# A change to a kernel

A Trainium2 kernel in raw Bass. Each change is traced through the code before it is run; then its result is given, and at the end why.

## The inputs

From the reference program:

~~~python
D_MODEL = 1024
BATCH = 1
SEQ = 512
DEPTH = 1
FOURIER_GROUPS = 4
FOURIER_WIDTH = D_MODEL // 2
FOURIER_GROUP_DIM = FOURIER_WIDTH // FOURIER_GROUPS
MLA_HEADS = 8
QK_NOPE_DIM = 64
QK_ROPE_DIM = 32
V_HEAD_DIM = (D_MODEL // 2) // MLA_HEADS
Q_LORA_RANK = 384
KV_LORA_RANK = 256
Q_BLOCK = 128
ROPE_THETA = 10000.0
D_FF = 2816
NORM_EPS = 1e-6
N_ADA = 9
W_IN_COLS = FOURIER_WIDTH + Q_LORA_RANK + KV_LORA_RANK + QK_ROPE_DIM + 2 * D_MODEL
SPLIT_1 = FOURIER_WIDTH
SPLIT_2 = SPLIT_1 + Q_LORA_RANK
SPLIT_3 = SPLIT_2 + KV_LORA_RANK
SPLIT_4 = SPLIT_3 + QK_ROPE_DIM
HEAD_DIM = 64
NSA_HEADS = 8
NSA_KV = 2
DSA_HEADS = 8
IDX_HEADS = 4
IDX_DIM = 64
CMP_LEN = 32
CMP_STRIDE = 16
CMP_HIDDEN = 2 * HEAD_DIM
SLC_LEN = 64
SLC_TOPN = 16
WIN = 512
DSA_TOPK = 256
D_FF_2 = 4 * D_MODEL
D_MIX = (NSA_HEADS + DSA_HEADS) * HEAD_DIM
EPS = 1e-6
SLC_Q_BLOCK = 16
NEG = -1e30
NSA_COLS = [NSA_HEADS * HEAD_DIM] + [NSA_KV * HEAD_DIM] * 6 + [NSA_HEADS * 3]
D_IN = sum(IN_COLS)
def setup_inputs(seed=0):
    out = dict(first_inputs(seed))
    for name, value in second_inputs(seed + 1).items():
        if name != "x":
            out[name + "_2"] = value
    return out
def setup_inputs(seed=0):
    import zlib
    import numpy as np
    out = dict(_drawn_inputs(seed))
    spreads = {}
    factors = {'ada_b': 4.127,
     'ffn1_norm': 8.0,
     'mix_norm': 8.0,
     'q_norm': 8.0,
     'w_q_up': 8.0,
     'kv_norm': 8.0,
     'w_kv_up': 4.817,
     'w_mla_out': 4.517,
     'ffn2_norm': 8.0,
     'b_ada_2': 3.469,
     'g_pre_mix_2': 4.467,
     'g_post_mix_2': 8.0,
     'g_pre_ffn_2': 8.0,
     'g_post_ffn_2': 8.0,
     'cmp_pe_k_2': 8.0,
     'cmp_pe_v_2': 56.514,
     'cmp_w1_k_2': 3.105,
     'cmp_w2_k_2': 3.165}
    for name, (base, spread) in spreads.items():
        noise = np.random.default_rng([zlib.crc32(name.encode()), seed]).standard_normal(out[name].shape)
        drawn = base * np.exp(spread * noise) if base else spread * noise
        out[name] = __import__('jax').numpy.asarray(drawn.astype(out[name].dtype))
    for name, factor in factors.items():
        out[name] = (out[name] * factor).astype(out[name].dtype)
    return out
~~~

## The kernel

This version passes the check below. Parts that the changes do not touch are left out, as marked.

~~~python
from contextlib import ExitStack
import numpy as np
import concourse.bass as bass
from concourse import mybir
F32 = mybir.dt.float32
F32R = mybir.dt.float32r
I32 = mybir.dt.int32
ALU = mybir.AluOpType
ACT = mybir.ActivationFunctionType
AX = mybir.AxisListType.X
P = 128
D = 1024
T = 512
NC = D // P
NQ = T // P
# ... lines 16 to 20 left out
NSA_HEADS, NSA_KV, HD = 8, 2, 64
IDX_HEADS = 4
CMP_LEN, CMP_STRIDE = 32, 16
N_CMP = (T - CMP_LEN) // CMP_STRIDE + 1
TOPK = min(256, T // 4)
NEG = -1e30
TAKEN = -3e38
EPS = 1e-6
START = 3
SLOT = 2048
# ... lines 31 to 35 left out
I2 = dict(qn=0, kc=512, vc=640, ks=768, vs=896, kw=1024, vw=1152, gl=1280, qd=1304, kd=1816, vd=1880,
# ... lines 37 to 43 left out
W_FO = W_DFT_S + 2
W_QUP = W_FO + 2
W_KVUP = W_QUP + 2
W_GATE = W_KVUP + 1
W_MLA = W_GATE + 8
# ... lines 49 to 56 stand in the diff
ADA_STEPS = ADA_1 + 6 * D // 256
ADA_STEPS_1 = 38
START_STEPS = (0, 4, 1, 5, 2, 6, 3, 7)
ADA_START = len(START_STEPS)
ROWS = ADA_START // 2
K_ID, K_R64, K_R96, K_CAUSAL, K_CADD, K_CMUL, K_FREQ = 0, 128, 256, 352, 864, 992, 1120
K_COLS = 1122
V_FFN1, V_MIX, V_FFN2, V_FINAL, V_QN, V_KVN, V_ADA1 = 0, 8, 16, 24, 32, 35, 37
V_ADA2, V_PREMIX, V_POSTMIX, V_PREFFN, V_POSTFFN = 128, 176, 184, 192, 200
V_PE = 256
# ... lines 67 to 80 left out
    for qc in range(NQ):
# ... lines 82 to 95 left out
def build(nc, a, out):
# ... lines 97 to 99 left out
    def place(name, shape, dt=F32, at=None):
        n = 4 * int(np.prod(shape[1:]))
        if at is None:
            at = used[0]
            used[0] += -(-n // 32) * 32
        return nc.alloc_sbuf_tensor_at(name, shape, dt, offset=at)
    def sem(name):
        return ctx.enter_context(nc.semaphore(name))
    raw = place("raw", [P, 2, SLOT])
    w_hi = place("w_hi", [P, 2, SLOT], F32R)
    w_lo = place("w_lo", [P, 2, SLOT], F32R)
    xT = place("xT", [P, NC, T])
    h_hi = place("h_hi", [P, NC, T], F32R)
    h_lo = place("h_lo", [P, NC, T], F32R)
    tt = place("tt", [P, 2, T])
# ... lines 115 to 119 left out
    kst = place("kst", [P, K_COLS])
    vec = place("vec", [P, 320])
# ... lines 122 to 128 left out
    def at(kb):
        assert arena + kb * KB <= end, kb
        return int(arena + kb * KB)
# ... lines 132 to 161 left out
    qn = place("qn", [P, 4, T], at=at(0))
    ks = place("ks", [P, T], at=at(8))
    kw = place("kw", [P, T], at=at(12))
    qd = place("qd", [P, 4, T], at=at(16))
    kd = place("kd", [P, T], at=at(24))
    v2 = place("v2", [P, NQ, 320], at=at(26))
    score = place("score", [P, 1152], at=at(31))
    ptc = place("ptc", [P, NSA_KV, T], at=at(36))
# ... lines 170 to 186 stand in the diff
    vc = place("vc", [P, T + CMP_STRIDE], at=at(78.0625))
    qi = place("qi", [P, 2, T], at=at(80.125))
    ki = place("ki", [P, T], at=at(84.125))
    relu = place("relu", [P, 2, T], at=at(86.125))
# ... lines 191 to 197 left out
    ps = ctx.enter_context(nc.psum_tensor("ps", [P, 8, 512], F32))
    B_ADA, B_NORM, B_NORM2 = 4, 5, 6
    id_in, row_summed, row_ready = sem("id_in"), sem("row_summed"), sem("row_ready")
    c_in = sem("c_in")
    start_in = [sem(f"start_in{q}") for q in range(ADA_START)]
    raw_in = [sem("raw_in0"), sem("raw_in1")]
    hi_done = sem("hi_done")
    split_done = sem("split_done")
    tile_used = sem("tile_used")
    x_in = [sem(f"x_in{j}") for j in range(4)]
    kst_in, vec_in, pos_in, w2_in = sem("kst_in"), sem("vec_in"), sem("pos_in"), sem("w2_in")
    set_up = sem("set_up")
    x_tr, vec_tr, vec_ready, c_ready = sem("x_tr"), sem("vec_tr"), sem("vec_ready"), sem("c_ready")
    ada_in = [sem("ada_in0"), sem("ada_in1")]
    ada_summed, ada_mm, mod_read = sem("ada_summed"), sem("ada_mm"), sem("mod_read")
    dve_step = sem("dve_step")
    x_ready, y_ready = sem("x_ready"), sem("y_ready")
    n_sq, n_acc, n_sum, n_std, n_rb = (sem(f"norm_{s}") for s in ("sq", "acc", "sum", "std", "rb"))
    l_sq, l_acc, l_sum, l_std, l_rb = (sem(f"lat_{s}") for s in ("sq", "acc", "sum", "std", "rb"))
    h_t, h_hi_done, h_lo_done = sem("h_t"), sem("h_hi_done"), sem("h_lo_done")
    l_t, l_hi_done, l_lo_done = sem("l_t"), sem("l_hi_done"), sem("l_lo_done")
    ffn = [{s: sem(f"ffn{i}_{s}") for s in ("silu", "hid")} for i in (1, 2)]
    f3 = {s: sem(f"ffn3_{s}") for s in ("relu", "sq", "hid")}
    win_mm, win_hi, win_free = sem("win_mm"), sem("win_hi"), sem("win_free")
    ang, sin_done = sem("ang"), sem("sin_done")
    rp_mm, rp_raw, rp_rot, rp_out = sem("rp_mm"), sem("rp_raw"), sem("rp_rot"), sem("rp_out")
    kv_mm, kv_ev, kr_copied = sem("kv_mm"), sem("kv_ev"), sem("kr_copied")
    at_s, at_nm, at_exp, at_tr, at_ev, at_pv, at_o, at_sum, at_pt = (sem(f"at_{s}") for s in ("s", "nm", "exp", "tr", "ev", "pv", "o", "sum", "pt"))
    o_hi_done, o_lo_done = sem("o_hi_done"), sem("o_lo_done")
    gate_mm, gate_done, yb_mm, yb_read, yb_sum, yb_hi, yb_lo = (
        sem(s) for s in ("gate_mm", "gate_done", "yb_mm", "yb_read", "yb_sum", "yb_hi", "yb_lo"))
    wo_mm = sem("wo_mm")
    nat_mm, nat_sig, nat_ev = sem("nat_mm"), sem("nat_sig"), sem("nat_ev")
# ... lines 231 to 237 stand in the diff
    wo2_mm = sem("wo2_mm")
    ident = kst[:, K_ID:K_ID + P]
    DIRECT = (4, 6)
    ON_DVE = NC - 2
# ... lines 242 to 248 left out
    def w2d(w):
        return w.rearrange("o (k p) m -> p (o k) m", p=P)
    def tile_plan():
        t = {}
        w_in, w_in2 = w2d(a["w_in"]), w2d(a["w_in_2"])
        def whole(src):
            return [(src, 0, src.shape[2], 0)], src.shape[1], src.shape[2]
        for j, (c0, n) in enumerate(((IN_Q, 256), (IN_Q + 256, 256), (IN_KV + P, P + ROPE_1), (0, 256), (256, 256))):
# ... lines 257 to 266 left out
        for j in range(4):
            t[W_OUT + j] = whole(w2d(a["w_out"])[:, :, 256 * j:256 * j + 256])
            t[W_OUT2 + j] = whole(w2d(a["w_out_2"])[:, :, 256 * j:256 * j + 256])
        def parts(*names):
            loads, c = [], 0
            for name, n in names:
                first = I2[name] if isinstance(name, str) else I2[name[0]] + name[1]
                loads.append((w_in2[:, :, first:first + n], c, n, 0))
                c += n
            return loads, NC, c
        t[W_IN2] = parts(("qi", 256))
        t[W_IN2 + 1] = parts(("kd", HD), ("kd", HD), ("ki", HD), ("ki", HD))
        t[W_IN2 + 2] = parts(("vs", 128), ("vw", 128))
        t[W_IN2 + 3] = parts(("gl", 24), ("vd", 64), ("wi", 4))
        for j in range(2):
# ... lines 282 to 294 stand in the diff
    arrived = {}
    for n in range(N_TILES):
        loads_before[n % 2] += len(plan[n][0]) if n in plan else 1
        arrived[n] = 16 * loads_before[n % 2]
    def slot(t, n, kc, cols):
        return t[:, n % 2, 0:kc * cols].rearrange("p (k c) -> p k c", c=cols)
    def ffn_tiles(i):
        w = (W_FFN1, W_FFN2)[i]
        gate_w, up_w, down_w = (w2d(a[f"ffn{i + 1}_w_{s}"]) for s in ("gate", "up", "down"))
# ... lines 304 to 309 left out
    def signal(ins, s, i, per, tiles=1):
        ins.then_inc(tile_used, tiles) if i % per == per - 1 else ins.then_inc(s, 1)
    def wait_product(eng, s, i, per, n0, tiles=1, before=0):
        if i % per == per - 1:
            eng.wait_ge(tile_used, n0 + (i // per + 1) * tiles)
# ... lines 315 to 321 stand in the diff
        else:
            eng.wait_ge(rp_mm, 6 + sum(1 - last for _, last in ROT2[:i + 1]))
    @block.sync
    def _(sp):
        sp.dma_start(kst[:, 0:P], a["kst"][:, 0:P]).then_inc(id_in, 16)
        x_rows = a["x"].rearrange("o (c p) d -> p (o c) d", p=P)
        for j in range(4):
            c = slice(2 * P * j, 2 * P * j + 2 * P)
# ... lines 330 to 340 left out
        def load_tile(n):
            loads, kc, cols = plan[n]
            sp.wait_ge(split_done, n - 1)
            for src, c0, m, p0 in loads:
                sp.dma_start(slot(raw, n, kc, cols)[p0:p0 + src.shape[0], :, c0:c0 + m], src).then_inc(raw_in[n % 2], 16)
        def load_gu(n0, i, w, it0, u, first=False):
            if not first:
                sp.wait_ge(split_done, n0 + 2 * i + u - 1)
            src = w[:, :, bass.ds((i + it0) * 256, 256)]
            sp.dma_start(slot(raw, n0 + u, NC, 256), src).then_inc(raw_in[(n0 + u) % 2], 16)
# ... lines 351 to 354 left out
        for i in range(2):
            halves, gate_w, up_w, down_w = ffn_tiles(i)
            for half, (n0, it0, iters) in enumerate(halves):
# ... lines 358 to 381 left out
                kc = iters
# ... lines 383 to 399 left out
        for half in range(2):
            n0 = W_FFN3 + 16 * half
            with sp.Fori(0, 4) as it:
                for u in range(2):
                    sp.wait_ge(split_done, it * 2 + (n0 + u - 1))
                    src = up_w[:, :, bass.ds(it * 512 + (2048 * half + 256 * u), 256)]
# ... lines 406 to 415 left out
    def _(pool):
        def split(n, kc, cols, i=0, per=0, first=False, rows=P):
            size = kc * cols
            src, hi, lo = (t[0:rows, n % 2, 0:size] for t in (raw, w_hi, w_lo))
# ... lines 420 to 447 left out
        for half in range(2):
# ... lines 449 to 458 left out
    def half_of(t, h, c=None):
        r = HD * (h % 2)
        return t[r:r + HD] if c is None else t[r:r + HD, c]
# ... lines 462 to 485 left out
    ATT = [dict(units=mla_units(), t0=0, u0=0, c0=0, o=o_nat1, p=p1, small=small1),
           dict(units=block2_units(), t0=4 * MLA_HEADS, u0=MLA_HEADS, c0=4, o=o_nat2, p=p2, small=small2)]
    B_S, B_T, B_O, B_PAIR = (0, 1, 2), (3, 5), (6, 7), 4
# ... lines 489 to 496 left out
        return sum(x["last"] and x["h"] % 2 == 1 for x in units[:u + 1])
    @block.tensor
    def _(pe):
        def mm3(o, wh, wl, xh, xl, start, stop):
# ... lines 501 to 509 stand in the diff
        def pair_of_groups(banks, n, h_ready, first_done=None):
            wh, wl = slot(w_hi, n, NC, 256), slot(w_lo, n, NC, 256)
            for k in range(NC):
                pe.wait_ge(h_lo_done, h_ready + k + 1)
                for m in range(2):
                    c = slice(P * m, P * m + P)
                    last = mm3(ps[:, banks[m]], wh[:, k, c], wl[:, k, c], h_hi[:, k], h_lo[:, k], k == 0, k == NC - 1)
                    if first_done is not None and k == NC - 1 and m == 0:
# ... lines 518 to 566 left out
        def start_columns(pair):
            if pair:
                pe.wait_ge(mod_read, pair)
            for q, ready in ((0, row_ready), (1, ada_summed)):
                pe.wait_ge(ready, pair + 1)
                rows = slice(0, (1, P)[q])
# ... lines 573 to 577 left out
        def first_gates(pair):
            wh, wl = slot(w_hi, 0, NC, 256), slot(w_lo, 0, NC, 256)
# ... lines 580 to 596 left out
        def gate_up(i, half, it, tiles=(0, 1)):
# ... lines 598 to 609 left out
        def run_ffn(i):
            f = ffn[i]
            halves = ffn_tiles(i)[0]
            for half, (n0, it0, iters) in enumerate(halves):
# ... lines 614 to 616 left out
                first = i == 0 and half == 0
# ... lines 618 to 623 left out
                with pe.Fori(0, 2) as jj:
                    for jo in range(2):
                        pe.wait_ge(x_ready, jj * 4 + (x0 + 2 * jo - 2))
                        for u in range(2):
# ... lines 628 to 630 left out
                            for m in range(2):
                                last = group(ps[:, 2 * jo + m], n, iters, 256, P * m, P, g_hi, g_lo,
                                             k0=iters * u, start=u == 0, stop=u == 1)
# ... lines 634 to 662 left out
        for gr in range(4):
# ... lines 664 to 687 left out
        for j in range(2):
            n = W_FO + j
            pe.wait_ge(split_done, n + 1)
            wh, wl = slot(w_hi, n, 4, 512), slot(w_lo, n, 4, 512)
# ... lines 692 to 812 left out
        wh, wl = slot(w_hi, W_OUT, NC, 256), slot(w_lo, W_OUT, NC, 256)
        for k in range(NC):
            pe.wait_ge(yb_lo, k + 1)
            for i in range(2):
                c = slice(P * i, P * i + P)
                last = mm3(ps[:, i], wh[:, k, c], wl[:, k, c], h_hi[:, k], h_lo[:, k], k == 0, k == NC - 1)
                if k == NC - 1:
                    signal(last, wo_mm, i, 2)
        for i in range(2, 8):
# ... lines 822 to 825 left out
            signal(group(ps[:, i % 4], n, NC, 256, P * (i % 2), P, h_hi, h_lo), wo_mm, i, 2)
# ... lines 827 to 830 left out
        R64 = kst[:, K_R64:K_R64 + P]
        pend = [None]
        r = [0]
        def flush():
# ... lines 835 to 844 stand in the diff
        def next_tile(n):
            pe.wait_ge(split_done, n + 1)
        n = W_IN2
        next_tile(n)
        pe.wait_ge(rp_raw, 9)
        signal(pair_of_groups((1, 0), n, 24, rp_mm), rp_mm, 1, 2)
        rot(9, R64, P, rp_raw2)
        pend[0], r[0] = 1, 2
        n = W_IN2 + 1
        next_tile(n)
        for c in range(2):
            proj(n, c)
        flush()
        next_tile(W_IN2 + 3)
# ... lines 859 to 868 left out
        pe.wait_ge(rp_out, 9 + 4)
        pe.wait_ge(nat_ev, 4)
        for j in range(12):
# ... lines 872 to 875 left out
            pe.matmul(ps[:, 6 + j % 2, 0:w], half_of(qi, h, h // 2)[:, P * qc:P * qc + P], half_of(ki, h)[:, 0:w],
                      start=True, stop=True).then_inc(ix_mm, 1)
        for j in range(2):
            next_tile(W_IN2 + 4 + j)
            for c in range(2):
                proj(W_IN2 + 4 + j, c)
            n = W_IN2 + 6
        next_tile(n)
        proj(n, 0)
# ... lines 885 to 941 stand in the diff
        attention(ATT[1])
        pe.wait_ge(o_lo_done, 12)
        for i in range(8):
            n = W_OUT2 + i // 2
            if i % 2 == 0:
                next_tile(n)
            if i >= 4:
                pe.wait_ge(y_ready, i - 3)
            signal(group(ps[:, i % 4], n, NC, 256, P * (i % 2), P, h_hi, h_lo), wo2_mm, i, 2)
        norm_sum(5)
        norm_sum(6)
        for half in range(2):
            n0 = W_FFN3 + 16 * half
            with pe.Fori(0, 4) as it:
                for u in range(2):
# ... lines 957 to 960 left out
                    pair_of_groups((2 * u, 2 * u + 1), n0 + u, 32).then_inc(tile_used, 1)
            pe.wait_ge(f3["relu"], 16 * half + 16 + START)
            n1 = n0 + 8
            with pe.Fori(0, 2) as jj:
                for jo in range(2):
                    pe.wait_ge(y_ready, jj * 4 + (8 * half + 8 + 2 * jo - 2))
                    for u in range(2):
# ... lines 968 to 970 left out
                        for m in range(2):
                            last = group(ps[:, 2 * jo + m], n, NC, 256, P * m, P, g_hi, g_lo,
                                         k0=8 * u, start=u == 0, stop=u == 1)
# ... lines 974 to 1000 left out
    def _(act):
        def rows(v, lo, n, r, c=0):
            src = v.rearrange("o (m p) -> (o m) p", p=P) if len(v.shape) == 2 else v.rearrange("(m p) -> m p", p=P)
# ... lines 1004 to 1086 left out
        def attention(att, oh):
            units, t0, u0, p, small = (att[k] for k in ("units", "t0", "u0", "p", "small"))
            steps = 4 * len(units)
            def exps(t):
# ... lines 1091 to 1095 left out
                src = ps[:, B_S[t % 3], 0:w] if x["mask"] is None else p[:, t % 3, 0:w]
# ... lines 1097 to 1124 left out
        for i in range(8):
            act.wait_ge(yb_sum, i + 1)
            act.copy(h_hi[:, i], tt[:, i % 2]).then_inc(yb_hi, 1)
# ... lines 1128 to 1130 left out
        act.dma_start(pos2[:], a["positions_2"].broadcast_to([P, T])).then_inc(pos_in, 16)
# ... lines 1132 to 1137 left out
        def raw_copy(i):
            wait_rot2(act, i)
            act.wait_ge(rp_out, 9 + i - 1)
            act.copy(rp_raw2[:, (9 + i) % 2], ps[:, (9 + i) % 2]).then_inc(rp_raw, 1)
        for i in range(4):
            raw_copy(i)
        for c in range(NQ):
            wait_product(act, nat_mm, c, NQ, W_IN2 + 2, tiles=2)
            act.activation(gsig[:, c, :], ps[:, 6 + c % 2, 256:280], ACT.Sigmoid).then_inc(nat_sig, 1)
        for j in range(12):
            act.wait_ge(ix_mm, j + 1)
            if j >= 2:
                act.wait_ge(ix_acc, j - 1)
            w = P * (2 + j // 4)
            act.activation(relu[:, j % 2, 0:w], ps[:, 6 + j % 2, 0:w], ACT.Relu).then_inc(ix_relu, 1)
        for i in range(4, 9):
# ... lines 1154 to 1184 stand in the diff
        norm_squares(act, 6, x_ready, X_ATT, xT)
        norm_root(act, 6)
        mod_high(act, 4, 72 + 24)
        for half in range(2):
            n0 = W_FFN3 + 16 * half
            with act.Fori(0, 4) as it:
                for j in range(4):
                    u, m = j // 2, j % 2
                    act.wait_ge(tile_used, it * 2 + (n0 + u + 1))
# ... lines 1194 to 1197 left out
        for m in range(NC):
            act.wait_ge(out_tr, m + 1)
            act.copy(o_nat[:, :, P * m:P * m + P], ps[:, m % 4].rearrange("p (c d) -> p c d", c=NQ)).then_inc(out_ev, 1)
    @block.vector
    def _(dve):
        count = [0]
        def step(ins):
            count[0] = count[0] + 1
            ins.then_inc(dve_step, 1)
            dve.wait_ge(dve_step, count[0])
# ... lines 1208 to 1247 left out
        def weighted_sum(dst, w, c):
            step(dve.tensor_scalar(dst, w[:, 0], cT[:, c, 0:1], None, ALU.mult))
            for j in range(1, NC):
                ins = dve.scalar_tensor_tensor(dst, w[:, j], cT[:, c, j:j + 1], dst, ALU.mult, ALU.add)
# ... lines 1252 to 1264 left out
        for lo, hi in ((0, 109), (128, 208), (256, 320)):
            ins = dve.tensor_copy(vec[:, lo:hi], ps[:, B_NORM2, lo:hi])
# ... lines 1267 to 1361 left out
        for j in range(8):
            g = 10 + j
            dve.wait_ge(win_hi, 4 + j + 1)
            sp2, gr = j % 2, j // 2
# ... lines 1366 to 1439 left out
        def attention(att, oh, ol, between=None):
            units, t0, u0, p, small = (att[k] for k in ("units", "t0", "u0", "p", "small"))
            steps = 4 * len(units)
            def maxima(t):
# ... lines 1444 to 1453 left out
                    step(dve.tensor_tensor_reduce(out=p[:, t % 3, 0:w], in0=s, in1=x["mask"](qc), scale=1.0, scalar=-3e38,
                                                  op0=ALU.add, op1=ALU.max, accum_out=mx))
                dve.tensor_scalar(small[:, 8 + t % 8:9 + t % 8], mx, -x["scale"], None, ALU.mult).then_inc(at_nm, 1)
            def normalised(u):
# ... lines 1458 to 1463 left out
                src = ps[:, B_O[u % 2]].rearrange("p (q d) -> p q d", q=NQ)[:, :, x["at"]:x["at"] + HD]
                rs_all = rs.unsqueeze(2).broadcast_to([P, NQ, HD])
                dst = att["o"][:, :, x["col"]:x["col"] + HD]
                if not x["added"]:
                    dve.tensor_tensor(dst, src, rs_all, ALU.mult).then_inc(at_o, 1)
                else:
# ... lines 1470 to 1472 left out
                    dve.tensor_tensor(new, src, rs_all, ALU.mult).then_inc(at_o, 1)
                    dve.wait_ge(at_o, u0 + u + 1)
                    dve.tensor_tensor(dst, dst, new, ALU.add).then_inc(at_sum, 1)
            def out_low(u):
                pair = finished_pair(att, u)
                if pair is not None:
                    dve.wait_ge(o_hi_done, att["c0"] + pair + 1)
                    dve.tensor_tensor(ol[:, pair], ps[:, B_PAIR], oh[:, pair].bitcast(F32),
                                      ALU.subtract).then_inc(o_lo_done, 1)
            for t in range(steps + 10):
                if t < steps:
                    maxima(t)
                if t % 4 == 0 and 0 <= t // 4 - 2 < len(units):
                    normalised(t // 4 - 2)
                if t % 4 == 1:
                    out_low(t // 4 - 3)
                if between and t % 3 == 2:
                    between(1)
        dve.wait_ge(rp_out, 9)
        dve.wait_ge(l_hi_done, 5)
        attention(ATT[0], o_hi, o_lo)
        for m in range(NC):
            dve.wait_ge(gate_done, m + 1)
            step(dve.tensor_tensor(ya[:, m], ya[:, m], gate[:, m], ALU.mult))
        for m in range(NC + 1):
            if m < NC:
                wait_product(dve, yb_mm, m, 4, W_MLA)
                dve.wait_ge(gate_done, 16)
                dve.tensor_tensor(gate[:, m], ps[:, m % 4], gate[:, 8 + m], ALU.mult).then_inc(yb_read, 1)
# ... lines 1502 to 1504 left out
                dve.tensor_tensor(tt[:, m % 2], gate[:, m], ya[:, m], ALU.add).then_inc(yb_sum, 1)
            if m >= 1:
# ... lines 1507 to 1509 left out
                dve.tensor_tensor(h_lo[:, k], tt[:, k % 2], h_hi[:, k].bitcast(F32), ALU.subtract).then_inc(yb_lo, 1)
        def mix_out(m):
            wait_product(dve, wo_mm, m, 2, W_OUT)
            dve.scalar_tensor_tensor(xT[:, m], ps[:, m % 4], column(mod, 40 + m), xT[:, m],
                                     ALU.mult, ALU.add).then_inc(x_ready, 1)
# ... lines 1515 to 1524 left out
        def final_norm(m):
            dve.scalar_tensor_tensor(xT[:, m], xT[:, m], column(vec, V_FINAL + m), rb[:],
                                     ALU.mult, ALU.mult).then_inc(x_ready, 1)
# ... lines 1528 to 1532 left out
        def rotate2(i, dst):
            rotate(9 + i, P, rp_raw2, tab2, dst)
        rotate2(0, qi[:, 0])
        rotate2(1, qi[:, 1])
        rotate2(2, kd[:])
        rotate2(3, ki[:])
        for t in (kc, vc):
# ... lines 1540 to 1548 stand in the diff
            step(dve.tensor_copy(v2[:, c, 0:256], ps[:, b, 0:256]))
            step(dve.tensor_copy(v2[:, c, 256:320], ps[:, b, 280:344]))
            dve.tensor_scalar(wsc[:, c, :], ps[:, b, 344:348], IDX_HEADS ** -0.5 * 64 ** -0.5, None, ALU.mult).then_inc(nat_ev, 1)
        dve.wait_ge(nat_ev, NQ)
        for j in range(12):
# ... lines 1554 to 1557 left out
            if h == 0:
                dve.tensor_scalar(s, relu[:, j % 2, 0:w], wsc[:, qc, 0:1], None, ALU.mult).then_inc(ix_acc, 1)
            else:
                dve.wait_ge(ix_acc, j)
                dve.scalar_tensor_tensor(s, relu[:, j % 2, 0:w], wsc[:, qc, h:h + 1], s, ALU.mult, ALU.add).then_inc(ix_acc, 1)
            if h == 3:
                dve.wait_ge(ix_acc, j + 1)
                step(dve.tensor_tensor(s, s, causal_mask(qc), ALU.add))
        ROUNDS = TOPK // 8
# ... lines 1567 to 1574 stand in the diff
        selected = [0]
        def select(rounds):
# ... lines 1577 to 1661 stand in the diff
        def out2(m):
            wait_product(dve, wo2_mm, m, 2, W_OUT2)
            dve.tensor_copy(y2[:, m], ps[:, m % 4]).then_inc(y_ready, 1)
        def add_normed(factor, first):
            def chunk(m):
                if m:
                    dve.wait_ge(x_ready, first + m)
                step(dve.scalar_tensor_tensor(tt[:, m % 2], y2[:, m], column(fac, factor + m), rb[:], ALU.mult, ALU.mult))
                dve.tensor_tensor(xT[:, m], xT[:, m], tt[:, m % 2], ALU.add).then_inc(x_ready, 1)
# ... lines 1671 to 1677 left out
        for half in range(2):
            n0 = W_FFN3 + 16 * half
            start = count[0]
            with dve.Fori(0, 4) as it:
                count[0] = it * 4 + start
                for j in range(4):
# ... lines 1684 to 1686 left out
                    dve.tensor_tensor(tt[:, j % 2], sg3[:, j], sg3[:, j], ALU.mult).then_inc(f3["sq"], 1)
# ... lines 1688 to 1724 left out
~~~

## The check

Each version is built for the chip and then run in the instruction-level simulator with its race detector on. The run must end, and the outputs must be finite and agree with the reference within bounds. A version can fail by a data race, a semaphore race, a deadlock, NaN or inf, wrong values, a read of memory that it has not written, or a refusal by the build. The simulator fills memory that was never written with NaN and refuses most reads of bytes that still belong to an earlier tile.

## Change 1, to the kernel above

~~~diff
--- before.py
+++ after.py
@@ -49,8 +49,9 @@
 W_OUT = W_MLA + 2
 W_FFN2 = W_OUT + 4
 W_IN2 = W_FFN2 + FFN_TILES
-W_CMP = W_IN2 + 10
-W_OUT2 = W_CMP + 4
+W_CMP = W_IN2 + 8
+W_QD = W_CMP + 2
+W_OUT2 = W_QD + 2
 W_FFN3 = W_OUT2 + 4
 N_TILES = W_FFN3 + 32
 ADA_1 = 9 * D // 256
@@ -170,17 +171,18 @@
     p2 = place("p2", [P, 3, T], at=at(40))
     o_nat2 = place("o_nat2", [P, NQ, D], at=at(46))
     v_diag = place("v_diag", [P, NSA_KV, 4, HD], at=at(86.5))
-    blk_hi = place("blk_hi", [P, CMP_LEN, NSA_KV, 32], F32R, at=at(46))
-    blk_lo = place("blk_lo", [P, CMP_LEN, NSA_KV, 32], F32R, at=at(54))
+    blk_hi = place("blk_hi", [P, 2, CMP_LEN // 2, NSA_KV * 32], F32R, at=at(46))
+    blk_lo = place("blk_lo", [P, 2, CMP_LEN // 2, NSA_KV * 32], F32R, at=at(54))
+    blk_sum = place("blk_sum", [P, CMP_LEN // 2, NSA_KV * 32], at=at(40))
     gsig = place("gsig", [P, NQ, 24], at=at(62))
     wsc = place("wsc", [P, NQ, 4], at=at(62.5))
     kcmp = place("kcmp", [P, 64], at=at(62.75))
     w2sb = place("w2sb", [P, 3, 64], at=at(63.5))
     hid_k = place("hid_k", [P, 2, 32], at=at(64.25))
     hid_v = place("hid_v", [P, 2, 4, 32], at=at(64.5))
-    cs = place("cs", [P, 2, 256], at=at(65.5))
+    cs = place("cs", [P, 2, 512], at=at(40))
     hid_nat = place("hid_nat", [HD, 2, P], at=at(65.5))
-    c8 = place("c8", [P, 4, 8], at=at(67.5))
+    c8 = place("c8", [P, 7, 16], at=at(67.5))
     tab2 = place("tab2", [P, 2, T], at=at(68))
     rp_raw2 = place("rp_raw2", [P, 2, T], at=at(72))
     kc = place("kc", [P, T + CMP_STRIDE], at=at(76))
@@ -231,7 +233,7 @@
     ix_mm, ix_relu, ix_acc = sem("ix_mm"), sem("ix_relu"), sem("ix_acc")
     vc_ev, blk_t, blk_hi_done, blk_lo_done = sem("vc_ev"), sem("blk_t"), sem("blk_hi_done"), sem("blk_lo_done")
     cm_o, cm_o_ev = sem("cmp_o"), sem("cmp_o_ev")
-    cm_hid, cm_hid_ev, blk_clear = sem("cm_hid"), sem("cm_hid_ev"), sem("blk_clear")
+    cm_hid, cm_hid_ev = sem("cm_hid"), sem("cm_hid_ev")
     cm_gelu, cm_kv, cm_kv_ev = sem("cm_gelu"), sem("cm_kv"), sem("cm_kv_ev")
     cm_s, cm_sub, cm_exp, cm_p, cm_tr, cm_ev = (sem(f"cmp_{s}") for s in ("s", "sub", "exp", "p", "tr", "ev"))
     out_tr, out_ev, out_done = sem("out_tr"), sem("out_ev"), sem("out_done")
@@ -282,13 +284,10 @@
             t[W_IN2 + 4 + j] = parts(*((("qn", HD * h), HD) for h in (2 * j, 2 * j + 4, 2 * j + 1, 2 * j + 5)))
         t[W_IN2 + 6] = whole(w_in2[:, :, I2["kc"]:I2["kc"] + 256])
         t[W_IN2 + 7] = parts(("ks", P), ("kw", P))
-        t[W_IN2 + 8] = whole(w_in2[:, :, I2["qd"]:I2["qd"] + 256])
-        t[W_IN2 + 9] = whole(w_in2[:, :, I2["qd"] + 256:I2["qd"] + 512])
+        for j in range(2):
+            t[W_QD + j] = whole(w_in2[:, :, I2["qd"] + 256 * j:I2["qd"] + 256 * j + 256])
         for j, name in enumerate(("cmp_w1_k_2", "cmp_w1_v_2")):
-            src = a[name].rearrange("o (l d) j -> d (o l) j", d=HD)
-            for u in range(2):
-                part = src[:, 16 * u:16 * u + 16, :]
-                t[W_CMP + 2 * j + u] = [(part, 0, P, 0), (part, 0, P, HD)], 16, P
+            t[W_CMP + j] = whole(w2d(a[name]))
         return t
     plan = tile_plan()
     loads_before = [0, 0]
@@ -315,7 +314,7 @@
         else:
             eng.wait_ge(s, before + i // per * (per - 1) + i % per + 1)
     ROT2 = [(W_IN2 + j, c) for j in (0, 1, 4, 5) for c in (0, 1)] + [(W_IN2 + 6, 0)]
-    ROT2 += [(W_IN2 + j, c) for j in (7, 8, 9) for c in (0, 1)]
+    ROT2 += [(n, c) for n in (W_IN2 + 7, W_QD, W_QD + 1) for c in (0, 1)]
     def wait_rot2(eng, i):
         if ROT2[i][1]:
             eng.wait_ge(tile_used, ROT2[i][0] + 1)
@@ -501,9 +500,11 @@
             pe.matmul(o, wh, xh, start=start, stop=False)
             pe.matmul(o, wh, xl, start=False, stop=False)
             return pe.matmul(o, wl, xh, start=False, stop=stop)
-        def group(o, n, kc, cols, c0, m, xh, xl, k0=0, start=True, stop=True):
+        def group(o, n, kc, cols, c0, m, xh, xl, k0=0, start=True, stop=True, middle=None):
             wh, wl = slot(w_hi, n, kc, cols), slot(w_lo, n, kc, cols)
             for k in range(kc):
+                if middle is not None and k == kc // 2:
+                    middle()
                 last = mm3(o, wh[:, k, c0:c0 + m], wl[:, k, c0:c0 + m], xh[:, k0 + k], xl[:, k0 + k],
                            start and k == 0, stop and k == kc - 1)
             return last
@@ -835,10 +836,10 @@
             if pend[0] is not None:
                 rot(9 + pend[0], R64, P, rp_raw2)
                 pend[0] = None
-        def proj(n, half):
+        def proj(n, half, middle=None):
             i = 9 + r[0]
             pe.wait_ge(rp_raw, i - 1)
-            signal(group(ps[:, i % 2], n, NC, 256, P * half, P, h_hi, h_lo), rp_mm, half, 2)
+            signal(group(ps[:, i % 2], n, NC, 256, P * half, P, h_hi, h_lo, middle=middle), rp_mm, half, 2)
             flush()
             pend[0] = r[0]
             r[0] += 1
@@ -885,57 +886,62 @@
         flush()
         pe.wait_ge(ix_relu, 11)
         group(ps[:, 6], n, NC, 256, P, P, h_hi, h_lo).then_inc(tile_used, 1)
-        for j in range(3):
-            next_tile(W_IN2 + 7 + j)
-            for c in range(2):
-                proj(W_IN2 + 7 + j, c)
+        next_tile(W_IN2 + 7)
+        for c in range(2):
+            proj(W_IN2 + 7, c)
         flush()
+        pe.wait_ge(vc_ev, 1)
         for j in range(2):
             pe.wait_ge(blk_lo_done, j + 1)
-            pe.wait_ge(vc_ev, 1)
-            for u in range(2):
-                n = W_CMP + 2 * j + u
-                next_tile(n)
-                wh, wl = slot(w_hi, n, 16, P), slot(w_lo, n, 16, P)
-                for l in range(16):
-                    bh, bl = (t[:, 16 * u + l].rearrange("p g n -> p (g n)") for t in (blk_hi, blk_lo))
-                    last = mm3(ps[0:2 * 32, (5, 7)[j], 0:P], bh, bl, wh[:, l], wl[:, l],
-                               u == 0 and l == 0, u == 1 and l == 15)
-                last.then_inc(tile_used, 1)
-        for j in range(2):
-            pe.wait_ge(cm_gelu, j + 1)
-            pe.transpose(ps[:, (3, 1)[j], 0:HD], hid_nat[:, j], ident[0:HD, 0:HD]).then_inc(cm_hid, 1)
-        pe.wait_ge(w2_in, 48)
-        pe.wait_ge(cm_hid_ev, 2)
-        pe.matmul(ps[:, 6, 0:64], w2sb[:, 0:2, :], hid_k[:, :, :], start=True, stop=True)
-        for gr in range(2):
-            last = pe.matmul(ps[:, 6, 64 + 64 * gr:128 + 64 * gr], hid_v[:, gr, :, :], w2sb[:, 2, :],
-                             start=True, stop=True)
-        last.then_inc(cm_kv, 1)
-        pe.wait_ge(cm_kv_ev, 1)
-        pe.wait_ge(rp_out, 9 + 15)
-        for qc in range(NQ):
-            if qc >= 2:
-                pe.wait_ge(cm_sub, qc - 1)
-            for h in range(NSA_HEADS):
-                gr = h // 4
-                last = pe.matmul(ps[:, 5 - qc % 2 + 2 * gr, 32 * (h % 4):32 * (h % 4) + 32],
-                                 half_of(qn, gr, h % 4)[:, P * qc:P * qc + P],
-                                 half_of(kcmp, gr)[:, 32 * gr:32 * gr + 32], start=True, stop=True)
-            last.then_inc(cm_s, 1)
-        for qc in range(NQ):
-            pe.wait_ge(cm_p, qc + 1)
-            if qc >= 2:
-                pe.wait_ge(cm_ev, qc - 1)
+            n = W_CMP + j
+            next_tile(n)
+            wh, wl = slot(w_hi, n, 16, P), slot(w_lo, n, 16, P)
+            for l in range(CMP_LEN // 2):
+                last = mm3(ps[0:2 * 32, (5, 7)[j], 0:P], blk_hi[:, j, l], blk_lo[:, j, l], wh[:, l], wl[:, l],
+                           l == 0, l == CMP_LEN // 2 - 1)
+            last.then_inc(tile_used, 1)
+        def hidden_turn():
+            for j in range(2):
+                pe.wait_ge(cm_gelu, j + 1)
+                pe.transpose(ps[:, (4, 6)[j], 0:HD], hid_nat[:, j], ident[0:HD, 0:HD]).then_inc(cm_hid, 1)
+        def keys_values():
+            pe.wait_ge(w2_in, 48)
+            pe.wait_ge(cm_hid_ev, 2)
+            pe.matmul(ps[:, 5, 0:64], w2sb[:, 0:2, :], hid_k[:, :, :], start=True, stop=True)
             for gr in range(2):
-                last = pe.transpose(ps[:, 3 * (qc % 2), P * gr:P * gr + P], cs[:, qc % 2, P * gr:P * gr + P], ident)
+                last = pe.matmul(ps[:, 5, 64 + 64 * gr:128 + 64 * gr], hid_v[:, gr, :, :], w2sb[:, 2, :],
+                                 start=True, stop=True)
+            last.then_inc(cm_kv, 1)
+        def cmp_scores():
+            pe.wait_ge(cm_kv_ev, 1)
+            pe.wait_ge(rp_out, 9 + 8)
+            for qc in range(NQ):
+                for h in range(NSA_HEADS):
+                    gr, hh = h % 2, h // 2
+                    last = pe.matmul(ps[:, 4 + qc // 2 + 2 * gr, P * (qc % 2) + 32 * hh:P * (qc % 2) + 32 * hh + 32],
+                                     half_of(qn, gr, hh)[:, P * qc:P * qc + P],
+                                     half_of(kcmp, gr)[:, 32 * gr:32 * gr + 32], start=True, stop=True)
+                if qc % 2:
+                    last.then_inc(cm_s, 1)
+        next_tile(W_QD)
+        proj(W_QD, 0, hidden_turn)
+        proj(W_QD, 1, keys_values)
+        next_tile(W_QD + 1)
+        proj(W_QD + 1, 0, cmp_scores)
+        proj(W_QD + 1, 1)
+        flush()
+        pe.wait_ge(cm_sub, 2)
+        for b in range(2):
+            pe.wait_ge(cm_p, b + 1)
+            for gr in range(2):
+                for q in range(2):
+                    last = pe.transpose(ps[:, 4 + b, P * (2 * gr + q):P * (2 * gr + q) + P],
+                                        cs[:, b, P * (2 * q + gr):P * (2 * q + gr) + P], ident)
             last.then_inc(cm_tr, 1)
         for qc in range(NQ):
-            pe.wait_ge(cm_ev, qc + 1)
-            if qc >= 2:
-                pe.wait_ge(cm_o_ev, qc - 1)
+            pe.wait_ge(cm_ev, qc // 2 + 1)
             for gr in range(NSA_KV):
-                last = pe.matmul(ps[:, 1 + qc % 2, 4 * HD * gr:4 * HD * gr + 4 * HD], ptc[:, gr, P * qc:P * qc + P],
+                last = pe.matmul(ps[:, (6, 7, 4, 5)[qc], 4 * HD * gr:4 * HD * gr + 4 * HD], ptc[:, gr, P * qc:P * qc + P],
                                  v_diag[:, gr, :, :], start=True, stop=True)
             last.then_inc(cm_o, 1)
         pe.wait_ge(cm_o_ev, NQ)
@@ -1154,31 +1160,30 @@
             raw_copy(i)
         act.wait_ge(tile_used, W_IN2 + 7)
         act.copy(vc[:, 0:T], ps[:, 6]).then_inc(vc_ev, 1)
-        for i in range(9, 15):
-            raw_copy(i)
-            if i in (10, 14):
-                j = (i - 10) // 4
-                act.wait_ge(blk_clear, 2)
-                act.wait_ge(blk_t, 2 * j + 2)
-                if j:
-                    act.wait_ge(tile_used, W_CMP + 2)
-                for gr in range(2):
-                    rows = slice(HD * gr, HD * gr + HD)
-                    last = act.copy(blk_hi[rows, :, gr, :], tt[rows].rearrange("p a (l n) -> p (a l) n", n=32))
-                last.then_inc(blk_hi_done, 1)
+        def blocks_high(j):
+            act.wait_ge(blk_t, j + 1)
+            act.copy(blk_hi[:, j], blk_sum[:]).then_inc(blk_hi_done, 1)
+        blocks_high(0)
+        raw_copy(9)
+        blocks_high(1)
+        raw_copy(10)
         for j in range(2):
-            act.wait_ge(tile_used, W_CMP + 2 * j + 2)
+            act.wait_ge(tile_used, W_CMP + j + 1)
             act.activation(hid_nat[:, j], ps[0:HD, (5, 7)[j], 0:P], ACT.Gelu_apprx_tanh).then_inc(cm_gelu, 1)
-        for qc in range(NQ):
-            act.wait_ge(cm_sub, qc + 1)
-            act.activation(cs[:, qc % 2], cs[:, qc % 2], ACT.Exp, scale=HD ** -0.5).then_inc(cm_exp, 1)
-        for qc in range(NQ):
-            act.wait_ge(cm_tr, qc + 1)
-            act.copy(ptc[:, :, P * qc:P * qc + P],
-                     ps[:, 3 * (qc % 2), 0:2 * P].rearrange("p (g q) -> p g q", g=2)).then_inc(cm_ev, 1)
+        raw_copy(11)
+        raw_copy(12)
+        for b in range(2):
+            act.wait_ge(cm_sub, b + 1)
+            act.activation(cs[:, b], cs[:, b], ACT.Exp, scale=HD ** -0.5).then_inc(cm_exp, 1)
+        raw_copy(13)
+        raw_copy(14)
+        for b in range(2):
+            act.wait_ge(cm_tr, b + 1)
+            act.copy(ptc[:, :, 2 * P * b:2 * P * b + 2 * P],
+                     ps[:, 4 + b].rearrange("p (g q) -> p g q", g=2)).then_inc(cm_ev, 1)
         for qc in range(NQ):
             act.wait_ge(cm_o, qc + 1)
-            act.copy(o_nat2[:, qc, 0:NSA_HEADS * HD], ps[:, 1 + qc % 2]).then_inc(cm_o_ev, 1)
+            act.copy(o_nat2[:, qc, 0:NSA_HEADS * HD], ps[:, (6, 7, 4, 5)[qc]]).then_inc(cm_o_ev, 1)
         attention(ATT[1], h_hi)
         norm_squares(act, 5, y_ready, 0, y2)
         norm_root(act, 5)
@@ -1540,9 +1545,6 @@
             step(dve.memset(t[:, T:T + CMP_STRIDE], 0.0))
         step(dve.memset(hid_k[:], 0.0))
         step(dve.memset(hid_v[:], 0.0))
-        for t in (blk_hi, blk_lo):
-            dve.memset(t[:].bitcast(F32), 0.0).then_inc(blk_clear, 1)
-        dve.wait_ge(blk_clear, 2)
         for c in range(NQ):
             dve.wait_ge(nat_sig, c + 1)
             b = 6 + c % 2
@@ -1567,8 +1569,8 @@
         def select_round(i):
             qc, r = 1 + i // ROUNDS, i % ROUNDS
             s = score[:, SCORE_AT[qc]:SCORE_AT[qc] + P * (qc + 1)]
-            step(dve.max(c8[:, 3, :], s))
-            step(dve.match_replace(out=s, in_to_replace=c8[:, 3, :], in_values=s, imm_value=TAKEN))
+            step(dve.max(c8[:, 6, 0:8], s))
+            step(dve.match_replace(out=s, in_to_replace=c8[:, 6, 0:8], in_values=s, imm_value=TAKEN))
             if r == ROUNDS - 1:
                 step(dve.tensor_scalar(s, s, TAKEN / 2, NEG, ALU.is_gt, ALU.mult))
         step(dve.memset(v_diag[:], 0.0))
@@ -1577,85 +1579,86 @@
             for _ in range(min(rounds, 3 * ROUNDS - selected[0])):
                 select_round(selected[0])
                 selected[0] += 1
-        for i in range(4):
-            rotate2(4 + i, qn[:, i])
-            select(2)
-        rotate2(8, kc[:, 0:T])
-        select(2)
-        for i, t in enumerate((ks, kw)):
-            rotate2(9 + i, t[:])
-            select(2)
         def blocks(j):
             src = (kc, vc)[j]
             if j:
                 dve.wait_ge(vc_ev, 1)
-            dve.wait_ge(rp_out, 9 + 9)
             v = src[:].rearrange("p (a b) -> p b a", b=CMP_STRIDE)
-            for c in range(2):
-                pe_col = vec[:, V_PE + 32 * j + 16 * c:V_PE + 32 * j + 16 * c + 16].unsqueeze(2).broadcast_to([P, 16, 32])
-                dve.tensor_tensor(tt[:, c].rearrange("p (l n) -> p l n", n=32), v[:, :, c:c + 32], pe_col,
-                                  ALU.add).then_inc(blk_t, 1)
-        def blocks_low(j):
-            dve.wait_ge(blk_t, 2 * j + 2)
-            dve.wait_ge(blk_hi_done, j + 1)
             for gr in range(2):
                 rows = slice(HD * gr, HD * gr + HD)
-                last = dve.tensor_tensor(blk_lo[rows, :, gr, :], tt[rows].rearrange("p a (l n) -> p (a l) n", n=32),
-                                         blk_hi[rows, :, gr, :].bitcast(F32), ALU.subtract)
-            last.then_inc(blk_lo_done, 1)
+                for odd in range(2):
+                    to = slice(HD * odd, HD * odd + HD)
+                    for c in range(2):
+                        l0 = V_PE + 32 * j + 16 * c + odd
+                        pe_col = vec[rows, l0:l0 + 15:2].unsqueeze(2).broadcast_to([HD, 8, 32])
+                        ins = dve.tensor_tensor(blk_sum[to, 8 * c:8 * c + 8, 32 * gr:32 * gr + 32],
+                                                v[rows, odd::2, c:c + 32], pe_col, ALU.add)
+            ins.then_inc(blk_t, 1)
+        def blocks_low(j):
+            dve.wait_ge(blk_t, j + 1)
+            dve.wait_ge(blk_hi_done, j + 1)
+            dve.tensor_tensor(blk_lo[:, j], blk_sum[:], blk_hi[:, j].bitcast(F32), ALU.subtract).then_inc(blk_lo_done, 1)
             dve.wait_ge(blk_lo_done, j + 1)
-        dve.wait_ge(rp_out, 9 + 11)
+        for i in range(4):
+            rotate2(4 + i, qn[:, i])
+            select(4)
+        rotate2(8, kc[:, 0:T])
+        dve.wait_ge(rp_out, 9 + 9)
         blocks(0)
+        select(2)
         blocks_low(0)
-        for i in range(4):
-            rotate2(11 + i, qd[:, i])
-            select(3)
-        dve.wait_ge(rp_out, 9 + 15)
         blocks(1)
-        select(4)
+        select(2)
         blocks_low(1)
+        select(1)
+        for i, t in enumerate((ks, kw)):
+            rotate2(9 + i, t[:])
+            select(1)
         dve.wait_ge(cm_hid, 1)
-        dve.tensor_copy(hid_k[:, :, 0:N_CMP], ps[:, 3, 0:HD].rearrange("p (g n) -> p g n", n=32)[:, :, 0:N_CMP]).then_inc(cm_hid_ev, 1)
+        dve.tensor_copy(hid_k[:, :, 0:N_CMP], ps[:, 4, 0:HD].rearrange("p (g n) -> p g n", n=32)[:, :, 0:N_CMP]).then_inc(cm_hid_ev, 1)
         dve.wait_ge(cm_hid, 2)
-        dve.tensor_copy(hid_v[:, :, :, 0:N_CMP], ps[:, 1, 0:HD].rearrange("p (g n) -> p g n", n=32)[:, :, 0:N_CMP]
+        dve.tensor_copy(hid_v[:, :, :, 0:N_CMP], ps[:, 6, 0:HD].rearrange("p (g n) -> p g n", n=32)[:, :, 0:N_CMP]
                         .unsqueeze(2).broadcast_to([P, NSA_KV, 4, N_CMP])).then_inc(cm_hid_ev, 1)
         dve.wait_ge(cm_kv, 1)
-        step(dve.tensor_copy(kcmp[:], ps[:, 6, 0:64]))
+        step(dve.tensor_copy(kcmp[:], ps[:, 5, 0:64]))
         for r in range(4):
             rows = slice(32 * r, 32 * r + 32)
-            last = dve.tensor_copy(v_diag[rows, :, r, :], ps[rows, 6, 64:192].rearrange("p (g d) -> p g d", g=NSA_KV))
+            last = dve.tensor_copy(v_diag[rows, :, r, :], ps[rows, 5, 64:192].rearrange("p (g d) -> p g d", g=NSA_KV))
         last.then_inc(cm_kv_ev, 1)
-        def per_head(col, qc):
-            return c8[:, col, :].unsqueeze(2).broadcast_to([P, 8, 32])
-        def mask8(first, qc):
-            return kst[:, first + 32 * qc:first + 32 * qc + 32].unsqueeze(1).broadcast_to([P, 8, 32])
+        def per_head(col):
+            return c8[:, col, :].unsqueeze(2).broadcast_to([P, 16, 32])
         def heads(t):
             return t.rearrange("p (h n) -> p h n", n=32)
-        def cmp_scores(qc):
-            s = heads(cs[:, qc % 2])
-            dve.wait_ge(cm_s, qc + 1)
-            if qc >= 2:
-                dve.wait_ge(cm_tr, qc - 1)
+        def cmp_scores(b):
+            s = cs[:, b]
+            dve.wait_ge(cm_s, b + 1)
+            mask = kst[:, K_CADD + 64 * b:K_CADD + 64 * b + 64].rearrange("p (q n) -> p q n", n=32).unsqueeze(2).broadcast_to([P, 2, 4, 32])
             for gr in range(2):
-                mask = kst[:, K_CADD + 32 * qc:K_CADD + 32 * qc + 32].unsqueeze(1).broadcast_to([P, 4, 32])
-                ins = dve.tensor_tensor(s[:, 4 * gr:4 * gr + 4], heads(ps[:, 5 - qc % 2 + 2 * gr, 0:128]), mask, ALU.add)
+                ins = dve.tensor_tensor(s.rearrange("p (q g h n) -> p q g h n", q=2, g=2, n=32)[:, :, gr],
+                                        ps[:, 4 + b + 2 * gr, 0:256].rearrange("p (q h n) -> p q h n", q=2, n=32), mask, ALU.add)
             step(ins)
-            step(dve.tensor_reduce(c8[:, 0, :], s, AX, ALU.max))
-            dve.tensor_tensor(s, s, per_head(0, qc), ALU.subtract).then_inc(cm_sub, 1)
-        def cmp_probs(qc):
-            s = heads(cs[:, qc % 2])
-            dve.wait_ge(cm_exp, qc + 1)
-            step(dve.tensor_reduce(c8[:, 1, :], s, AX, ALU.add))
-            step(dve.reciprocal(c8[:, 1, :], c8[:, 1, :]))
-            g = gsig[:, qc, :].rearrange("p (h b) -> p h b", b=3)[:, :, 0]
-            step(dve.tensor_tensor(c8[:, 2, :], c8[:, 1, :], g, ALU.mult))
-            step(dve.tensor_tensor(s, s, mask8(K_CMUL, qc), ALU.mult))
-            dve.tensor_tensor(s, s, per_head(2, qc), ALU.mult).then_inc(cm_p, 1)
-        for qc in range(NQ + 1):
-            if qc < NQ:
-                cmp_scores(qc)
-            if qc >= 1:
-                cmp_probs(qc - 1)
+            step(dve.tensor_reduce(c8[:, b, :], heads(s), AX, ALU.max))
+            dve.tensor_tensor(heads(s), heads(s), per_head(b), ALU.subtract).then_inc(cm_sub, 1)
+        def cmp_probs(b):
+            s = cs[:, b]
+            dve.wait_ge(cm_exp, b + 1)
+            step(dve.tensor_reduce(c8[:, 2 + b, :], heads(s), AX, ALU.add))
+            step(dve.reciprocal(c8[:, 2 + b, :], c8[:, 2 + b, :]))
+            g = gsig[:, 2 * b:2 * b + 2, :].rearrange("p q (h b) -> p q h b", b=3)[:, :, :, 0]
+            step(dve.tensor_tensor(c8[:, 4 + b, :].rearrange("p (q h) -> p q h", q=2),
+                                   c8[:, 2 + b, :].rearrange("p (q h) -> p q h", q=2), g, ALU.mult))
+            if b == 0:
+                none = kst[:, K_CMUL:K_CMUL + 32].unsqueeze(1).broadcast_to([P, 8, 32])
+                step(dve.tensor_tensor(heads(s[:, 0:256]), heads(s[:, 0:256]), none, ALU.mult))
+            dve.tensor_tensor(heads(s), heads(s), per_head(4 + b), ALU.mult).then_inc(cm_p, 1)
+        rotate2(11, qd[:, 0])
+        for b in range(2):
+            cmp_scores(b)
+        rotate2(12, qd[:, 1])
+        for b in range(2):
+            cmp_probs(b)
+        for i in range(2, 4):
+            rotate2(11 + i, qd[:, i])
         dve.wait_ge(rp_out, 9 + 15)
         dve.wait_ge(cm_o_ev, NQ)
         attention(ATT[1], h_hi, h_lo, between=select)
~~~

### Trace

**Step 1. Hunks.**
- Tile numbers: `W_CMP = W_IN2 + 8` (2 tiles), `W_QD = W_CMP + 2`, `W_OUT2 = W_QD + 2`.
- Buffers: `blk_hi`/`blk_lo` become [P,2,16,64]; `blk_sum` and a larger `cs` go at 40 KB over `p2`; `c8` becomes [P,7,16].
- `blk_clear` goes, with its memsets and waits.
- Plan: the cmp weights become one [128,16,128] tile each, and qd moves to `W_QD`. `ROT2` follows.
- PE: `group`/`proj` gain `middle`. Compression uses banks 5 and 7, then 4..7, inside the qd projections.
- - ACT: `blocks_high` and reordered raw copies; exps and the evictions into `ptc` run per pair of query chunks.
- DVE: select uses `c8[:, 6, 0:8]`; blocks, scores and probabilities are rewritten, and the arguments of `select` change.

**Step 2. Tiles.** `whole(w2d(a[name]))` puts row 128k+p at [p,k]. With row = 64l+d this gives l = 2k + p//64. Size 16·128 = 2048 equals `SLOT`. N_TILES drops by 2, so slot parity is kept. PE uses the tiles in the order +7, W_CMP, W_CMP+1, W_QD, W_QD+1, each with one `tile_used`. The loops that load and split these tiles are left out, as is most of the splitter body.

**Step 3. Block layout.** Is every element written with the right l? `v[rows, odd::2, c:c+32]` gives token 16(n+c)+2m+odd, and `blk_sum[to, 8c+m]` has k = 8c+m, p//64 = odd, so l = 16c+2m+odd. The position column `l0:l0+15:2` has 8 entries with the same l. Two gr, two odd and two c cover all 128×16×64. For n=31, c=1 the tokens are 512..527, the zeroed tail of `kc`/`vc`. The removed memset is therefore not needed. Both SBUF inputs start on the same `rows`; only the output moves to the other half.

**Step 4. Space.** `blk_sum` is 16·64·4 = 4 KB, 40..44; `cs` is 2·512·4 = 4 KB, the same range; `p2` is 40..46. `c8` takes 448 B from 67.5, under 68. `blk_hi` is 46..54 and `blk_lo` 54..62. Does `cs` overwrite live `blk_sum`? DVE writes `cs` after `blocks_low(1)`, which waited `blk_hi_done` 2 (ACT's read) and `blk_lo_done` 2 (its own). `blocks(1)` likewise follows `blocks_low(0)` with both waits. The single `blk_t` increment sits on the last of eight DVE operations; the Trainium skill calls this queue strict FIFO, with engine updates firing on completion.

**Step 5. PSUM.**
- Bank 7 for `W_CMP+1`: the twelfth relu precedes the `vc` copy on ACT, and PE waits `vc_ev`.
- `hidden_turn` writes 4 and 6 after `cm_gelu`; 6's `vc` read is also behind `vc_ev`.
- `keys_values` writes 5 after `cm_hid_ev` 2, itself behind both gelus.
- `cmp_scores` writes 4..7 after `cm_kv_ev`. Its row tiles gr 0 and 1 go to different banks (4/5 against 6/7), which avoids the row-tile collision the Trainium skill's PSUM page describes.
- The transposes into 4 and 5 wait `cm_sub` 2; outputs into 6, 7 wait `cm_ev` 1, and into 4, 5 wait `cm_ev` 2.
- The open projection group stays in bank 0 or 1, so a start elsewhere does not clear its bits.

The banks of `rot` are left out.

**Step 6. Deadlock?** ACT: `blocks_high(0)`, raw 9, `blocks_high(1)`, raw 10, gelus, raw 11, 12, exps, raw 13, 14.
- `blocks(0)` needs `rp_out` 18, met by rotation 8. Raw 9 needs `rp_out` 17, and raw 10 needs 18, so both pass.
- `hidden_turn` needs gelus, which need only `W_CMP` tiles and raw 10.
- `keys_values` needs DVE past rotations 9 and 10, whose `rot` calls were flushed earlier.
- Raw 13 stands after both exps. These need `cm_sub` 2, hence `cm_s` 2, incremented inside `proj(W_QD + 1, 0, cmp_scores)` before `rot` of 13. DVE's rotation 11 before `cmp_scores` needs the `rot` flushed in `proj(W_QD, 1)`, which needs raw 11.
- Raw 14 needs `rp_out` 22, given by `rotate2(12)`, placed before `cmp_probs`.

The chain moves on the printed lines.

**Step 7. Scores.** `cs[:, b]` is (q g h n) = 2·2·4·32 = 512. Bank 4+b+2gr holds 128q+32hh, which matches `[:, :, gr]`. The mask has q, h, n as three free dimensions. The transpose source 128(2q+gr) goes to 128(2gr+q), and ACT splits by g, filling `ptc` columns 256b..256b+255. Gate order 8q+4g+h agrees with `gsig`. `K_CMUL` is kept for chunk 0 alone: a row from 31 on sees a block, so later chunks have masked entries already 0 after exp. The table's contents are left out.

**Step 8. Selection budget.** `TOPK` = min(256, 128) = 128, so `ROUNDS` = 16 and 48 rounds are needed; chunk 3 has rounds 32..47. Only the last round of a chunk executes `s > TAKEN / 2` times `NEG`, which turns scores into a mask.

Before: 4·2 + 2 + 2·2 + 4·3 + 4 = 30 rounds ran before attention. The remaining 18 came from `between(1)` at t = 2, 5, ..., the last at t = 53.

After: 4·4 = 16, then 2, 2, 1, 1, 1, giving 23. The qd rotations no longer call `select`. The remaining 25 finish at t = 2 + 3·24 = 74.

**Step 9. Is the mask read before t = 74?** Each unit takes four steps (`steps = 4 * len(units)`, `normalised(t // 4 - 2)`). Block 2 has 8 NSA heads with two further branches (ks, kw), 16 units, and 8 DSA heads, by the constants and the 12 pairs awaited on `o_lo_done`; `block2_units` itself is left out. With 24 units, eight of them DSA, the first DSA unit is at index 16 at the latest, steps 64..67, so its chunk-3 step is no later than t = 67. The old budget, done at t = 53, fits that order.

At t = 67, `maxima(t)` runs before the next `between`, at t = 68. Calls at t = 2..65 number 22, so 23 + 22 = 45 rounds are done. Chunk 2 needs 32 and is ready. Chunk 3 needs 48 and is not.

**Step 10. Effect.** `tensor_tensor_reduce` adds `x["mask"](qc)`, here still raw scores with `TAKEN` at the 104 chosen keys. The chosen keys are suppressed and the unchosen remain: nearly the complement of the selection. The next DSA head reads at t = 71 with 46 rounds done, wrong again; at t = 75 all 48 are done. Everything here is on DVE and goes through `step`, which waits for each operation, so no race arises. The sums around -3e38 stay finite in fp32, and exp gives 0 or an ordinary number. Does a later line finish the selection first? The diff calls `attention(ATT[1], h_hi, h_lo, between=select)` directly after the waits, with no `select` between.

**Step 11. Weighing.** Layout, aliasing, banks and waits close. The selection budget falls seven rounds and ends after the first read of the chunk-3 mask. That is deterministic: two DSA heads get wrong attention for 128 rows. The uncertainty is the hidden unit list and the size of the bound. Forecast: finite outputs that disagree with the reference.

Verdict before the run: it gives wrong values (chance of passing: 16 in 100).

### Result

The version failed with a data race.

~~~text
PsumBankConflict: PSUM bank conflict (core 0): PE WRITE(ps) and the earlier DVE READ(ps) both use PSUM bank 2, partitions 0-31, and nothing orders them: the earlier instruction is DVE instruction #1148 and engine PE is only synchronized with DVE instructions through #1146.
Prior Instruction I-11561 : DVE TensorTensor wait:S[rp_rot]>=23 out=[dt.float32@tt_55_set+512:[[1024, 128], [1, 512]]] in=[dt.float32@ps_set+1024:[[4096, 128], [1, 512]], dt.float32@tab2_119_set+512:[[1024, 128], [1, 512]]] op=AluOpType.mult  update:S[dve_step]++1
Current Instruction I-5977 :  PE Matmult out=[dt.float32@ps_set+1024:[[4096, 128], [1, 384]]] in=[dt.float32@ks_97_set:[[512, 64], [1, 384]], dt.float32@qn_96_set+256:[[2048, 64], [1, 128]]] start_tensor_calc=True stop_tensor_calc=True tile_size=(64, 128) tile_position=(0, 0)  update:S[at_s]++1
~~~

## Trying a fix

PE's `at_s` matmul writes `ps` at element 1024, bank 2, while DVE #1148, the product waiting `rp_rot` 23 (rotation 13), reads it. PE knows DVE only through #1146, likely the last `cm_p`. `pe.wait_ge(cm_o_ev, NQ)` leads back through ACT and the transposes to `cm_p` 2; DVE runs `rotate2` 13 and 14 only afterwards. The change replaced PE's `rp_out` wait of `9 + 15` by `9 + 8`, enough for `qn` but not for `qd` or the rotation banks. The full count before attention is enough for PE; restoring it inside `cmp_scores` would deadlock, since `rot` of 13 comes later. Separately, steps 8 to 10 find seven selection rounds lost, another missing precondition of attention. The last loop can supply them; there they delay no compression input.

~~~diff
--- before.py
+++ after.py
@@ -946,4 +946,5 @@
             last.then_inc(cm_o, 1)
         pe.wait_ge(cm_o_ev, NQ)
+        pe.wait_ge(rp_out, 9 + 15)
         attention(ATT[1])
         pe.wait_ge(o_lo_done, 12)
@@ -1660,4 +1661,5 @@
         for i in range(2, 4):
             rotate2(11 + i, qd[:, i])
+            select(4)
         dve.wait_ge(rp_out, 9 + 15)
         dve.wait_ge(cm_o_ev, NQ)
~~~

Count 24 puts every rotation read, and the `qd` writes, before PE's attention. Both last rotations need only `rot` and raw copies that PE and ACT issue before this wait, so no cycle forms. Eight added rounds give 31 before attention; the other 17 end at t = 50, before the old t = 53. No space is added. The risk is a further fault hidden by the early stop, in left-out lines of `attention` or in the rewritten compression layout. Chance of passing: 85 in 100.

The patched version passed the check.

The run confirms that with both hunks the version passes; the patched version was not run on a chip. The wait cures the fault, giving up overlap of PE's first attention steps with the last two rotations. `select(4)`, not tested alone, moves eight rounds ahead of attention; that the mask is read before t = 74 rests on the left-out `block2_units`. The cause's "(rotation 13)" is likely: it rests on the left-out `rotate`.

## Why change 1 failed

The rule is in the message and the Trainium skill's PSUM page: a TensorE write meeting a VectorE read in one bank and quadrant is an error, and the hardware does not arbitrate. Before the change, a PE wait ahead of the compressed scores covered every rotation. DVE's own wait does not hold PE. If the timing brings the two together on hardware, the run ends with that error and the read can return wrong data (not run).

The trace in hindsight. Step 5 went wrong. It listed the new users of banks 4 to 7, noted that the banks of `rot` are left out, and never carried the check on to `attention(ATT[1])`, whose `B_S` covers 0, 1 and 2. Step 6 followed `rp_out` only for progress; no step listed what the removed `pe.wait_ge(rp_out, 9 + 15)` had ordered. The printed code shows enough to raise the question. Projections hold banks 0 and 1, the new scores hold 4 to 7, and `flush()` still runs meanwhile, which leaves 2 and 3 for rotation products.

Step 10's "no race arises" held only for the selection on DVE. Step 11's "banks and waits close" was false: bank 2 had lost the wait that ordered it.

The count in steps 8 and 9 stands: 23 rounds before attention and the last of 25 more at t = 74. No run showed wrong values from it, and when the mask is first read rests on a list left out. In the patched version 31 rounds stand before attention and the last ends at t = 50.

To carry over. When a change weakens or moves a wait, list every later access the old wait ordered, in SBUF and on every PSUM bank, and find for each the chain of waits, direct or through other engines, that still orders it; another engine's own wait does not by itself hold this one.
